# A change to a kernel

A Trainium2 kernel in raw Bass. Each change is traced through the code before it is run; then its result is given, and at the end why.

## The inputs

From the reference program:

~~~python
D_MODEL = 1024
BATCH = 1
SEQ = 1024
DEPTH = 2
DEC_BATCH = 8
DEC_SEQ = 8
PAST_LEN = 8192
PAGE_SIZE = 128
N_EVEN = (DEPTH + 1) // 2
N_ODD = DEPTH // 2
HEAD_DIM = 64
SB_HEADS = 8
SB_WIDTH = SB_HEADS * HEAD_DIM
SB_BLOCK = 128
SSM_WIDTH = D_MODEL // 2
SSM_GROUP = 16
SSM_GROUPS = SSM_WIDTH // SSM_GROUP
SSM_STATE = 64
DIL_PATTERNS = ((128, 1), (512, 4), (2048, 16))
DIL_HEADS = 4
DIL_WIDTH = DIL_HEADS * HEAD_DIM
DIL_BLOCK = 128
ML_HEADS = 4
ML_HEAD_DIM = 128
ML_WIDTH = ML_HEADS * ML_HEAD_DIM
ML_CHUNK = 64
D_FF = 4 * D_MODEL
ROPE_THETA = 10000.0
LN_EPS = 1e-5
DN_ALPHA = (2 * DEPTH) ** 0.25
DN_BETA = (8 * DEPTH) ** -0.25
EVEN_IN = 3 * SB_WIDTH + SSM_WIDTH
EVEN_OUT = SB_WIDTH + SSM_WIDTH
ODD_IN = 3 * len(DIL_PATTERNS) * DIL_WIDTH + 4 * ML_WIDTH + 2 * ML_HEADS
ODD_OUT = DIL_WIDTH + ML_WIDTH
kernel_name = "hybrid_sb_s5_dilated_mlstm_step"
~~~

The reference program's inputs, by name, type and shape:

~~~text
x_prompt: float32 [1, 1024, 1024]
x_sample: float32 [8, 8, 1024]
cache_sb_kv: float32 [1, 640, 128, 2, 8, 64]
state_ssm: float32 [1, 8, 2, 32, 64]
cache_dil0_kv: float32 [1, 8, 128, 2, 4, 64]
cache_dil1_kv: float32 [1, 8, 512, 2, 4, 64]
cache_dil2_kv: float32 [1, 8, 2048, 2, 4, 64]
state_mlstm_c: float32 [1, 8, 4, 128, 128]
state_mlstm_n: float32 [1, 8, 4, 128]
state_mlstm_m: float32 [1, 8, 4]
page_table: int32 [8, 64]
w_in_even: float32 [1, 1024, 2048]
w_out_even: float32 [1, 1024, 1024]
sb_bias: float32 [1, 8]
ssm_lambda_re: float32 [1, 32, 64]
ssm_lambda_im: float32 [1, 32, 64]
ssm_log_dt: float32 [1, 32]
ssm_b_re: float32 [1, 32, 64, 16]
ssm_b_im: float32 [1, 32, 64, 16]
ssm_c_re: float32 [1, 32, 16, 64]
ssm_c_im: float32 [1, 32, 16, 64]
ssm_d: float32 [1, 32, 16]
ssm_w_glu: float32 [1, 512, 512]
w_in_odd: float32 [1, 1024, 4360]
w_out_odd: float32 [1, 768, 1024]
mlstm_b_if: float32 [1, 2, 4]
ln_mix_g: float32 [2, 1024]
ln_mix_b: float32 [2, 1024]
ln_ffn_g: float32 [2, 1024]
ln_ffn_b: float32 [2, 1024]
ffn_w1: float32 [2, 1024, 4096]
ffn_w2: float32 [2, 4096, 1024]
~~~

## The kernel

This version passes the check below. Parts that the changes do not touch are left out, as marked.

~~~python
from contextlib import ExitStack
import numpy as np
import concourse.bass as bass
import concourse.mybir as mybir
F32 = mybir.dt.float32
I32 = mybir.dt.int32
F32R = mybir.dt.float32r
ALU = mybir.AluOpType
ACT = mybir.ActivationFunctionType
AX = mybir.AxisListType
P = 128
SEQ = 1024
DB, DS = 8, 8
NSMP = DB * DS
NT = SEQ + NSMP
D = 1024
KD = D // P
TT = 9
# ... lines 19 to 22 left out
SBH, HD = 8, 64
PAGE, NPAGES = 128, 64
# ... lines 25 to 46 left out
def load_exp_and_ln(nc):
    nc.scalar.add_instruction(mybir.InstLoadActFuncSet(name=nc.get_next_instruction_name(), act_func_set_id=EXP_AND_LN,
                                                       engine=mybir.EngineType.Activation, ins=[], outs=[]))
class Chain:
    def __init__(self, eng, sem, base=0):
        self.eng, self.sem, self.n, self.base = eng, sem, 0, base
    def __call__(self, ins):
        self.n += 1
        ins.then_inc(self.sem, 1)
# ... lines 56 to 71 left out
def norm_and_turn(K, tag, gain=None, bias=None, outs=None, parts=None):
# ... lines 73 to 75 left out
    with ExitStack() as ctx:
        sb = lambda name, shape: ctx.enter_context(nc.sbuf_tensor(f"{tag}_{name}", shape, F32))
# ... lines 78 to 84 left out
        with nc.Block() as block:
# ... lines 86 to 96 left out
            def _(v):
# ... lines 98 to 105 left out
                def normalise(t):
# ... lines 107 to 109 left out
                    v.tensor_scalar(K.x[0:r, t, :], K.x[0:r, t, :], agg[0:r, t, 0:1], rstd[0:r, t:t + 1],
                                    ALU.subtract, ALU.mult).then_inc(centred, 1)
# ... lines 112 to 115 left out
                def copy_out(t):
                    r = rows_of(t)
                    if low is not None:
                        for h in range(2):
                            v.wait_ge(high, 2 * t + h + 1)
                            f, cols = slice(4 * h, 4 * h + 4), slice(t * P, t * P + r)
                            v.tensor_tensor(low[:, f, cols], banks[(2 * t + h) % 4][:, :, 0:r], high_part[:, f, cols].bitcast(F32), ALU.subtract).then_inc(copied[h], 1)
# ... lines 123 to 176 left out
def project_even(K, T):
    nc, io = K.nc, K.io
    w_in = io["w_in_even"][0].rearrange("(k p) n -> p k n", p=P)
    with ExitStack() as ctx:
# ... lines 181 to 195 left out
        last = {s: max(i for i, u in enumerate(units) if u[0] == s) + 1 for s in range(4)}
# ... lines 197 to 211 left out
        with nc.Block() as block:
            @block.sync
            def _(sp):
                for s, (col, _) in enumerate(SLABS[:2]):
                    sp.dma_start(slab[s][:, :, :], w_in[:, :, col:col + 512]).then_inc(w_loaded[s], 16)
                for s in (2, 3):
                    sp.wait_ge(done, last[s - 2])
                    sp.dma_start(slab[s - 2][:, :, :], w_in[:, :, SLABS[s][0]:SLABS[s][0] + 512]).then_inc(w_loaded[s - 2], 16)
                for t in range(TT):
# ... lines 221 to 223 left out
                    for kind, src in (("kn", kn[0:r, t % 2, :]), ("v", T["v"][0:r, t, :])):
                        which, n = nth[(1, kind, t, 0, 512)]
                        sp.wait_ge(copied[which], n)
                        sp.dma_start(rows[:, 0 if kind == "kn" else 1, :], src).then_inc(
# ... lines 228 to 261 left out
def stick_prompt(K, T):
# ... lines 263 to 265 left out
    with ExitStack() as ctx:
        sb = lambda name, shape: ctx.enter_context(nc.sbuf_tensor("sp_" + name, shape, F32))
# ... lines 268 to 277 left out
        with nc.Block() as block:
# ... lines 279 to 360 left out
            def _(g):
                step = Chain(g, pool)
                g.wait_ge(loaded, 48)
                for u in range(NU):
                    ke = (units[u][1] + 1) * P
                    g.wait_ge(summed, u + 1)
                    step(g.tensor_tensor(z[:, u % 3, 0:ke], z[:, u % 3, 0:ke], l[:, u % 3, 0:ke], ALU.subtract))
# ... lines 368 to 394 left out
ROWS = SBH * DS
def stick_sample(K, T):
# ... lines 397 to 400 left out
    with ExitStack() as ctx:
        sb = lambda name, shape, dt=F32: ctx.enter_context(nc.sbuf_tensor("ss_" + name, shape, dt))
        more = sb("kv", [P, 2, 4, 2 * HW])
# ... lines 404 to 407 left out
        table = sb("table", [1, DB * NPAGES], I32)
        bias, cap, ones, carry, carry0 = sb("bias", [P, 1]), sb("cap", [P, 1]), sb("ones", [P, 1]), sb("carry", [P, 1]), sb("carry0", [P, 4])
        mask, zn, ln_, wnT = sb("mask", [P, 2, 4, NSMP]), sb("zn", [P, 4, NSMP]), sb("ln", [P, 4, NSMP]), sb("wnT", [NSMP, 4, P])
        newacc, hmask, sel, om = sb("newacc", [P, 4, HW]), sb("hmask", [P, HW]), sb("sel", [P, 2 * DS]), sb("om", [P, HW])
# ... lines 412 to 421 left out
        with nc.Block() as block:
            @block.sync
            def _(sp):
                sp.dma_start(table[:, :], io["page_table"].rearrange("b n -> (b n)").rearrange("(a n) -> a n", a=1)).then_inc(S["tab"], 16)
                for half in range(2):
                    for h in range(SBH):
                        p = half * ROWS + h * DS
                        sp.dma_start(bias[p:p + DS, :], io["sb_bias"][0, h:h + 1].partition_broadcast(DS)).then_inc(S["ld"], 16)
# ... lines 430 to 434 left out
                with sp.Fori(0, DB // 2) as i:
                    for s in range(STEPS):
                        sp.wait_ge(S["pv_done"], i * STEPS + s + 1)
                        for j in range(4):
                            at = (j // 2) * NPAGES + NPAGES - 2 - 2 * s + j % 2
                            page = sp.value_load(table[0:1, bass.ds(i * (2 * NPAGES) + at, 1)], min_val=0, max_val=n_pool - 1)
                            sp.dma_start(kv[s % 4][:, j, :], cache[bass.ds(page, 1), :, :]).then_inc(kv_loaded[s % 4][j // 2], 16)
            @block.tensor
            def _(pe):
# ... lines 444 to 463 left out
                with pe.Fori(0, DB // 2) as i:
# ... lines 465 to 514 left out
                    for c in range(4):
                        mm = pe.matmul(wb[:, 256 + c * 2 * DS:256 + (c + 1) * 2 * DS], om[:, c * P:(c + 1) * P], sel[:, :],
# ... lines 517 to 519 left out
            def _(v):
# ... lines 521 to 524 left out
                for j in range(4):
                    for hh in range(2):
                        lo, at = HD * hh, (2 * j + hh) * DS
                        v.tensor_copy(qbd[lo:lo + HD, :, j, at:at + DS],
# ... lines 529 to 543 left out
                step(v.tensor_tensor(flat(zn[:, :, :]), flat(zn[:, :, :]), flat(ln_[:, :, :]), ALU.subtract))
# ... lines 545 to 555 left out
                with v.Fori(0, DB // 2) as i:
# ... lines 557 to 590 left out
                    v.tensor_copy(K.xT[:, 0:4, bass.ds(SEQ + i * (2 * DS), 2 * DS)],
                                  wb[:, 256:256 + 8 * DS].rearrange("p (a b) -> p a b", a=4)).then_inc(S["out"], 1)
            @block.gpsimd
            def _(g):
                g.sem_inc(S["arg"], 2)
                with g.Fori(0, DB // 2) as i:
                    for s in range(STEPS):
                        g.wait_ge(S["summed"], i * STEPS + s + 1)
                        g.tensor_tensor(z[:, s % 2, :], z[:, s % 2, :], l[:, s % 2, :], ALU.subtract).then_inc(S["arg"], 1)
# ... lines 600 to 639 left out
SJ = SG * SS // P
TC = 128
# ... lines 642 to 648 left out
def state_space(K, T):
    nc, io = K.nc, K.io
    uT = T["uT"]
    with ExitStack() as ctx:
        sb = lambda name, shape, dt=F32: ctx.enter_context(nc.sbuf_tensor("s5_" + name, shape, dt))
# ... lines 654 to 657 left out
        cT = bpad
        cn = sb("cn", [P, 2, 4, 2, SS])
        E = sb("E", [P, 2, SJ, TC])
        tmp = sb("tmp", [P, 2, SJ * TC // 2])
# ... lines 662 to 665 left out
        with nc.Block() as block:
            @block.sync
            def _(sp):
                flat = lambda n: io[n][0].rearrange("g p -> (g p)").rearrange("(j p) -> p j", p=P)
                with nc.allow_non_contiguous_dma(reason="small"):
                    sp.dma_start(lam[:, 0, :], flat("ssm_lambda_re"), allow_slow_non_contiguous=True).then_inc(ld, 16)
                    sp.dma_start(lam[:, 1, :], flat("ssm_lambda_im"), allow_slow_non_contiguous=True).then_inc(ld, 16)
                    for half in range(2):
                        src = io["ssm_log_dt"][0].rearrange("(j a) -> a j", a=2)[half]
                        sp.dma_start(ldt[half * SS:(half + 1) * SS, :], src.partition_broadcast(SS), allow_slow_non_contiguous=True).then_inc(ld, 16)
# ... lines 676 to 684 left out
            (dt, lrdt, th, n_, red, mag, sn, cs_, ar, ai, den, rden, am1, t0, t1, gr, gi, ab) = (cf[:, k, :] for k in range(18))
# ... lines 686 to 695 left out
            def _(v):
# ... lines 697 to 727 left out
                tt(gr, t0, rden, ALU.mult)
                tt(t0, ai, lr, ALU.mult)
                tt(t1, am1, li, ALU.mult)
                tt(t0, t0, t1, ALU.subtract)
                tt(gi, t0, rden, ALU.mult)
                wide = lambda c: c.unsqueeze(2).to_broadcast([P, SJ, SC])
                tt(bb[:, 0], bn[:, 0], wide(gr), ALU.mult)
                tt(tmpb[:, :, :], bn[:, 1], wide(gi), ALU.mult)
                tt(bb[:, 0], bb[:, 0], tmpb[:, :, :], ALU.subtract)
                tt(bb[:, 1], bn[:, 1], wide(gr), ALU.mult)
                tt(tmpb[:, :, :], bn[:, 0], wide(gi), ALU.mult)
                tt(bb[:, 1], bb[:, 1], tmpb[:, :, :], ALU.add)
                step(v.memset(K.x[:, 0:4, :].rearrange("p a b -> p (a b)"), 0.0))
                for r in range(2):
                    for half in range(2):
                        lo = half * SS
                        for jj in range(4):
                            at = 32 * jj + SC * half
                            v.tensor_copy(bpad[lo:lo + SS, r, jj::4, at:at + SC], bb[lo:lo + SS, r, jj::4, :]).then_inc(own, 1)
                            step.n += 1
                v.wait_ge(own, step.n)
                v.sem_inc(pt, 100)
                step(v.tensor_copy(E[:, 0, :, 0:1], cs_.unsqueeze(2)))
                step(v.tensor_copy(E[:, 1, :, 0:1], sn.unsqueeze(2)))
                m = 1
                while m < TC:
                    er, ei = E[:, 0, :, 0:m], E[:, 1, :, 0:m]
                    lr_, li_ = (E[:, r, :, m - 1:m].to_broadcast([P, SJ, m]) for r in range(2))
                    ta, tb = (tmp[:, q, 0:SJ * m].rearrange("p (j m) -> p j m", j=SJ) for q in range(2))
                    tt(ta, er, lr_, ALU.mult)
                    tt(tb, ei, li_, ALU.mult)
                    tt(E[:, 0, :, m:2 * m], ta, tb, ALU.subtract)
                    tt(ta, er, li_, ALU.mult)
                    tt(tb, ei, lr_, ALU.mult)
                    tt(E[:, 1, :, m:2 * m], ta, tb, ALU.add)
                    m *= 2
                for r in range(2):
                    for j in range(SJ // 4):
                        n = r * 4 + j
                        v.wait_ge(pc, n + 1)
                        step(v.tensor_copy(bT[:, r, 4 * j:4 * j + 4, :], stt[n][:, :, :]))
                step(v.memset(K.x[:, 0:4, :].rearrange("p a b -> p (a b)"), 0.0))
                v.sem_inc(pt, 1)
                for r in range(2):
                    v.wait_ge(pc, 9 + r)
                    for half in range(2):
                        lo = half * SS
                        for jj in range(4):
                            at = 32 * jj + SC * half
                            step(v.tensor_scalar(cT[lo:lo + SS, r, jj::4, at:at + SC], stt[r][lo:lo + SS, :, at:at + SC],
                                                 1.0 if r == 0 else -1.0, None, ALU.mult))
                v.wait_ge(pc, 11)
                for r in range(2):
                    step(v.tensor_copy(h0[:, r], stt[2][:, :, :].rearrange("p a b -> p (a b)")[:, 0:2 * SJ * DB]
                                       .rearrange("p (j b r) -> p r j b", b=DB, r=2)[:, r]))
            @block.tensor
            def _(pe):
                pe.wait_ge(pt, 100)
                for r in range(2):
                    for j in range(SJ // 4):
                        for c in range(4):
                            mm = pe.transpose(stt[r * 4 + j][:, c, :], bpad[:, r, 4 * j + c, :], K.ident[:, :])
                        mm.then_inc(pc, 1)
                pe.wait_ge(pt, 101)
                for r in range(2):
                    for q in range(4):
                        mm = pe.transpose(stt[r][:, q, :], cn[:, r, q].rearrange("p a b -> p (a b)"), K.ident[:, :])
                    mm.then_inc(pc, 1)
                for j in range(SJ):
                    mm = pe.transpose(stt[2][:, :, :].rearrange("p a b -> p (a b)")[:, j * 2 * DB:(j + 1) * 2 * DB], h0n[:, j, :],
                                      K.ident[0:2 * DB, 0:2 * DB])
                mm.then_inc(pc, 1)
        T.update(mag=cf[:, 5, :], bT=bT, cT=cT, E=E, ssm_d=ssm_d, h0=h0)
        state_space_scan(K, T, stt, ctx)
def state_space_scan(K, T, bank, ctx):
    nc, io = K.nc, K.io
    uT, mag, bT, cT, E = T["uT"], T["mag"], T["bT"], T["cT"], T["E"]
    JG = 4
    NCH, NJG = SEQ // TC, SJ // JG
    units = [(c, g) for c in range(NCH) for g in range(NJG)]
    NU = len(units)
# ... lines 809 to 822 stand in the diff
    xin = [[flat(bank[2 * s + r]) for r in range(2)] for s in range(2)]
    y_bank = [flat(bank[4]), flat(bank[5])]
    SU = NJG
    all_units = units + [(NCH, g) for g in range(NJG)]
    NA = len(all_units)
    def span(c):
        return (c * TC, TC) if c < NCH else (SEQ, NSMP)
    def table(r, g, c):
        e = E[:, r, g * JG:(g + 1) * JG, :]
        return e if c < NCH else e[:, :, 0:DS].unsqueeze(2).to_broadcast([P, JG, DB, DS])
    def view(ap2d, c):
        n = span(c)[1]
        a = ap2d[:, 0:JG * n].rearrange("p (j t) -> p j t", j=JG)
        return a if c < NCH else a.rearrange("p j (b t) -> p j b t", b=DB)
    with nc.Block() as block:
        @block.tensor
        def _(pe):
            def inputs(u):
                c, g = all_units[u]
                t0, n = span(c)
                if u >= 2:
                    pe.wait_ge(rot, u - 1)
                for r in range(2):
                    for jj in range(JG):
                        j = g * JG + jj
                        mm = pe.matmul(xin[u % 2][r][:, jj * n:(jj + 1) * n], bT[:, r, j, :], uT[:, g, t0:t0 + n],
                                       start=True, stop=True)
                mm.then_inc(proj, 1)
            def outputs(u):
# ... lines 852 to 863 stand in the diff
                    inputs(s)
                if s >= 2:
                    outputs(s - 2)
            pe.wait_ge(lastc, NU)
            for r in range(2):
                mm = pe.transpose(bank[6][0:SJ, r, :], last[:, r, :], K.ident[:, :])
            mm.then_inc(tsem, 1)
            pe.wait_ge(lastc, NA)
            for q in range(4):
                if q == 1:
                    pe.wait_ge(yc, NA)
                b = bank[7] if q == 0 else bank[q]
                for jj in range(4):
                    mm = pe.transpose(b[0:2 * DB, jj, :], hs_last[:, 4 * q + jj].rearrange("p b r -> p (b r)"), K.ident[:, :])
                mm.then_inc(tsem, 1)
        @block.vector
        def _(v):
            step = Chain(v, dv)
            def rotate_in(u):
                c, g = all_units[u]
                n = JG * span(c)[1]
                v.wait_ge(proj, u + 1)
                if u >= 2:
                    v.wait_ge(scn, u - 1)
                ir, ii = view(xin[u % 2][0], c), view(xin[u % 2][1], c)
                er, ei = table(0, g, c), table(1, g, c)
                o_r, o_i, t = view(xr[:, u % 2, 0, :], c), view(xr[:, u % 2, 1, :], c), view(ta[:, :], c)
                v.tensor_tensor(o_r, ir, er, ALU.mult).then_inc(dv, 1)
                step.n += 1
                step(v.tensor_tensor(t, ii, ei, ALU.mult))
                step(v.tensor_tensor(o_r, o_r, t, ALU.add))
                v.tensor_tensor(o_i, ii, er, ALU.mult).then_inc(dv, 1)
                step.n += 1
                step(v.tensor_tensor(t, ir, ei, ALU.mult))
                v.tensor_tensor(o_i, o_i, t, ALU.subtract).then_inc(rot, 1)
                v.wait_ge(rot, u + 1)
            def scan(u):
                c, g = all_units[u]
                if u >= 2:
                    v.wait_ge(st, u - 1)
                if c < NCH:
                    if u >= NJG:
                        v.wait_ge(lastc, u - NJG + 1)
                    for r in range(2):
                        for jj in range(JG):
                            j = g * JG + jj
                            ins = v.tensor_tensor_scan(hg[:, u % 2, r, jj * TC:(jj + 1) * TC], mag[:, j:j + 1].to_broadcast([P, TC]),
                                                       xr[:, u % 2, r, jj * TC:(jj + 1) * TC],
                                                       0.0 if c == 0 else last[:, r, j:j + 1], ALU.mult, ALU.add)
                            if r == 1 and jj == JG - 1:
                                ins.then_inc(scn, 1)
                            else:
                                ins.then_inc(dv, 1)
                                step.n += 1
                    v.wait_ge(dv, step.n)
                else:
                    js = slice(g * JG, (g + 1) * JG)
                    for r in range(2):
                        first = view(xr[:, u % 2, r, :], c)[:, :, :, 0]
                        t = tg_s[:, :, :]
                        step(v.tensor_tensor(t, T["h0"][:, r, js, :], mag[:, js].unsqueeze(2).to_broadcast([P, JG, DB]), ALU.mult))
                        step(v.tensor_tensor(first, first, t, ALU.add))
                    step(v.tensor_copy(r0[:, :, :], mag[:, js].unsqueeze(2).to_broadcast([P, JG, NSMP])))
                    step(v.memset(r0[:, :, :].rearrange("p j (b t) -> p j b t", b=DB)[:, :, :, 0], 0.0))
                    n = JG * NSMP
                    for r in range(2):
                        ins = v.tensor_tensor_scan(hg[:, u % 2, r, 0:n], r0[:, :, :].rearrange("p a b -> p (a b)"), xr[:, u % 2, r, 0:n],
                                                   0.0, ALU.mult, ALU.add)
                        if r:
                            ins.then_inc(scn, 1)
# ... lines 934 to 939 stand in the diff
                v.wait_ge(yd, u + 1)
                v.scalar_tensor_tensor(K.xT[:, 4 + g, t0:t0 + n], uT[:, g, t0:t0 + n], T["ssm_d"][:, g:g + 1],
                                       y_bank[u % 2][:, 0:n], ALU.mult, ALU.add).then_inc(yc, 1)
            tg_s = ctx.enter_context(nc.sbuf_tensor("sc_tgs", [P, JG, DB], F32))
            for s in range(NA + 2):
                if s < NA:
                    rotate_in(s)
# ... lines 947 to 952 stand in the diff
                v.wait_ge(tsem, 2 + q)
                v.tensor_copy(outs[:, 4 * q:4 * q + 4, :], (bank[7] if q == 0 else bank[q])[0:2 * DB, :, :]).then_inc(osem, 1)
        @block.gpsimd
        def _(g_):
            step = Chain(g_, pl)
            for u in range(NA):
                c, g = all_units[u]
                n = span(c)[1]
                g_.wait_ge(scn, u + 1)
                if u >= 2:
# ... lines 963 to 983 stand in the diff
            sp.wait_ge(osem, 5)
            for r in range(2):
                sp.dma_start(io["ssm_prompt"][0, 0, r].rearrange("g p -> (g p)").rearrange("(j p) -> j p", p=P), outp[:, r, :]).then_inc(sto, 16)
            sp.dma_start(io["ssm_sample"][0].rearrange("b r g p -> (b r) (g p)"), outs[:, :, :].rearrange("r j p -> r (j p)")).then_inc(sto, 16)
            sp.wait_ge(sto, 48)
def gate_and_project(K, T):
    nc, io = K.nc, K.io
    with ExitStack() as ctx:
        sb = lambda name, shape: ctx.enter_context(nc.sbuf_tensor("gp_" + name, shape, F32))
        wg, sq, y = sb("wg", [P, 4, 512]), sb("sq", [P, 4, NT]), sb("y", [P, 4, NT])
        banks = [ctx.enter_context(nc.psum_tensor(f"gp_b{i}", [P, 512], F32)) for i in range(8)]
        ld, xs, gd, sg, gs, done, fin = (K.sem("gp_" + n) for n in ("ld", "xs", "gd", "sg", "gs", "done", "fin"))
        units = [(f, n0, nn) for f in range(4) for n0, nn in N_SLICES]
        with nc.Block() as block:
            @block.sync
            def _(sp):
                sp.dma_start(wg[:, :, :], io["ssm_w_glu"][0].rearrange("(k p) n -> p k n", p=P)).then_inc(ld, 16)
            @block.vector
            def _(v):
                step = Chain(v, K.sem("gp_dv"))
                for f in range(4):
                    g = K.xT[:, 4 + f, :]
                    step(v.tensor_tensor(sq[:, f, :], g, g, ALU.mult))
                    step(v.tensor_scalar(sq[:, f, :], sq[:, f, :], GELU_A, 1.0, ALU.mult, ALU.add))
                    v.tensor_tensor(sq[:, f, :], sq[:, f, :], g, ALU.mult).then_inc(xs, 1)
                for f in range(4):
                    v.wait_ge(sg, f + 1)
                    v.tensor_tensor(y[:, f, :], K.xT[:, 4 + f, :], sq[:, f, :], ALU.mult).then_inc(gd, 1)
                v.wait_ge(gd, 4)
                for i, (f, n0, nn) in enumerate(units):
                    v.wait_ge(gs, i + 1)
                    v.tensor_tensor(K.xT[:, 4 + f, n0:n0 + nn], y[:, f, n0:n0 + nn], sq[:, f, n0:n0 + nn], ALU.mult).then_inc(fin, 1)
            @block.scalar
            def _(a):
                for f in range(4):
                    a.wait_ge(xs, f + 1)
                    a.activation(sq[:, f, :], sq[:, f, :], ACT.Sigmoid, scale=float(GELU_B)).then_inc(sg, 1)
                a.wait_ge(gd, 4)
                for i, (f, n0, nn) in enumerate(units):
                    a.wait_ge(done, i + 1)
                    a.activation(sq[:, f, n0:n0 + nn], banks[i % 8][:, 0:nn], ACT.Sigmoid).then_inc(gs, 1)
            @block.tensor
            def _(pe):
                pe.wait_ge(ld, 16)
                pe.wait_ge(gd, 4)
                for i, (f, n0, nn) in enumerate(units):
                    if i >= 8:
                        pe.wait_ge(gs, i - 7)
                    for k in range(4):
                        mm = pe.matmul(banks[i % 8][:, 0:nn], wg[:, k, f * P:(f + 1) * P], y[:, k, n0:n0 + nn],
                                       start=(k == 0), stop=(k == 3))
                    mm.then_inc(done, 1)
def project_out(K, tag, w_out, kt, reload):
    nc, io = K.nc, K.io
    with ExitStack() as ctx:
        w = ctx.enter_context(nc.sbuf_tensor(tag + "_w", [P, kt, D], F32))
        banks = [ctx.enter_context(nc.psum_tensor(f"{tag}_b{i}", [P, 512], F32)) for i in range(8)]
        x_loaded = [K.sem(f"{tag}_x{t}") for t in range(TT)] if reload else None
        w_loaded, done, added = K.sem(tag + "_wl"), K.sem(tag + "_dn"), K.sem(tag + "_ad")
        with nc.Block() as block:
            @block.sync
            def _(sp):
                sp.dma_start(w[:, :, :], w_out.rearrange("(k p) n -> p k n", p=P)).then_inc(w_loaded, 16)
                if reload:
                    for t in range(TT):
                        src = io["x_prompt"][0, t * P:(t + 1) * P, :] if t < TT - 1 else io["x_sample"].rearrange("b s d -> (b s) d")
                        sp.dma_start(K.x[0:rows_of(t), t, :], src).then_inc(x_loaded[t], 16)
            @block.tensor
            def _(pe):
                pe.wait_ge(w_loaded, 16)
                for u in range(2 * TT):
                    t, r = u // 2, rows_of(u // 2)
                    if u >= 8:
                        pe.wait_ge(added, u - 7)
                    for k in range(kt):
                        mm = pe.matmul(banks[u % 8][0:r, :], K.xT[:, k, t * P:t * P + r], w[:, k, (u % 2) * 512:(u % 2 + 1) * 512],
                                       start=(k == 0), stop=(k == kt - 1))
                    mm.then_inc(done, 1)
            @block.vector
            def _(v):
# ... lines 1064 to 1072 left out
NTP = TT * P
THIRDS = [(0, 364), (364, 364), (728, 360)]
def feed_forward(K, tag, layer, xH, xL):
# ... lines 1076 to 1078 left out
    KF = FC // P
# ... lines 1080 to 1082 left out
    with ExitStack() as ctx:
        sb = lambda name, shape, dt=F32: ctx.enter_context(nc.sbuf_tensor(f"{tag}_{name}", shape, dt))
# ... lines 1085 to 1088 left out
        hh, hl = (sb(n, [P, 2, KF, NTP], F32R) for n in ("hh", "hl"))
# ... lines 1090 to 1092 left out
        up, relu, squared, h_high, h_split, down, added, scaled, padded = (
            K.sem(f"{tag}_{n}") for n in ("up", "relu", "sq", "hh", "hl", "dn", "add", "scl", "pad"))
        w1_high, w2_high, w1_split, w2_split = (K.sem(f"{tag}_{n}") for n in ("w1h", "w2h", "w1s", "w2s"))
        def steps(body, last):
            def run(eng):
# ... lines 1098 to 1102 left out
                if last:
                    last(NFC // 2 - 1, 2)
# ... lines 1105 to 1108 left out
        with nc.Block() as block:
            @block.sync
            def _(sp):
# ... lines 1112 to 1127 left out
                def last(i, c):
                    sp.wait_ge(w2_split, count(i, c, 1, -1))
                    load_w2(i, c - 1)
                steps(body, last)(sp)
            @block.tensor
            def _(pe):
# ... lines 1134 to 1148 left out
                def go_down(i, c):
# ... lines 1150 to 1152 left out
                    for u in range(DOWN):
                        ts, cs = slice(u // 2 * P, (u // 2 + 1) * P), slice(u % 2 * 512, (u % 2 + 1) * 512)
                        pe.wait_ge(added, count(i, c, DOWN, u + 1))
                        products(dn_b[(c * DOWN + u) % 4][:, :],
                                 [((hh[:, s, k, ts], hl[:, s, k, ts]), (w2h[:, k, cs], w2l[:, k, cs])) for k in range(KF)]).then_inc(down, 1)
# ... lines 1158 to 1164 left out
            def _(a):
# ... lines 1166 to 1174 left out
                def body(i, c):
                    if not first(i, c):
                        high_w2(i, c - 1, count(i, c, 32, 16))
                    for u in range(UP + 1):
# ... lines 1179 to 1184 left out
                        if u >= 1:
# ... lines 1186 to 1189 left out
                            a.activation(hh[:, c % 2, f, n0:n0 + nn], h[:, (u - 1) % HSLOTS, 0:nn], ACT.Copy).then_inc(h_high, 1)
# ... lines 1191 to 1194 left out
            def _(g):
                def body(i, c):
                    for u in range(UP):
                        f, (n0, nn) = u // 3, THIRDS[u % 3]
                        g.wait_ge(h_high, count(i, c, UP, u + 1))
                        g.tensor_tensor(hl[:, c % 2, f, n0:n0 + nn], h[:, u % HSLOTS, 0:nn],
                                        hh[:, c % 2, f, n0:n0 + nn].bitcast(F32), ALU.subtract).then_inc(h_split, 1)
                steps(body, None)(g)
            @block.vector
            def _(v):
                v.memset(h[:, 0, 0:P], 0.0).then_inc(scaled, 1)
                v.wait_ge(scaled, 1)
                for part in (hh, hl):
                    v.tensor_copy(part[:, :, :, NT:NTP], h[:, 0, 0:NTP - NT].unsqueeze(1).unsqueeze(1).to_broadcast([P, 2, KF, NTP - NT])).then_inc(padded, 1)
# ... lines 1209 to 1213 left out
                def low_w(high_done, low, high, done, i, c):
                    v.wait_ge(high_done, count(i, c, 1, 1))
                    v.tensor_tensor(flat(low[:, :, :]), raw[:, :], flat(high[:, :, :]).bitcast(F32), ALU.subtract).then_inc(done, 1)
# ... lines 1217 to 1237 left out
                def last(i, c):
                    low_w(w2_high, w2l, w2h, w2_split, i, c - 1)
                    add(i, c - 1, range(DOWN))
                steps(body, last)(v)
# ... lines 1242 to 1250 left out
    step = tile_step(g)
    r, at = t * P // (SEQ // step), t * P % (SEQ // step)
    return slice(at * step + r, (at + P - 1) * step + r + 1, step)
def dilated_project(K, G, g):
# ... lines 1255 to 1259 left out
    with ExitStack() as ctx:
        sb = lambda name, shape: ctx.enter_context(nc.sbuf_tensor(tag + name, shape, F32))
# ... lines 1262 to 1282 left out
        with nc.Block() as block:
            @block.sync
            def _(sp):
                sp.dma_start(w[:, :, :], w_in).then_inc(ld, 16)
                sp.dma_start(rope[:, :, :, :], io["c_rope"][g]).then_inc(ld, 16)
                for t in range(TT):
                    for part, dst in stores(t):
                        sp.wait_ge(rotated, t + 1)
                        sp.dma_start(dst[:, 0, :], qk[part, t % 2, DW:2 * DW]).then_inc(k_stored[t % 2], 16)
                        sp.wait_ge(v_copied, t + 1)
                        sp.dma_start(dst[:, 1, :], vd[part, t, :]).then_inc(v_stored, 16)
# ... lines 1294 to 1327 left out
            def _(v):
                v.wait_ge(ld, 32)
                for t in range(TT):
# ... lines 1331 to 1335 left out
                    for n, dst in ((0, a_), (1, b_)):
                        ins = v.tensor_tensor(dst[0:r, t % 2, :].rearrange("p (h x) -> p h x", x=HD // 2), halves,
                                              rope[0:r, t, n, :].unsqueeze(1).to_broadcast([r, 4 * DILH, HD // 2]), ALU.mult)
                    ins.then_inc(products, 1)
            @block.gpsimd
            def _(p):
                for t in range(TT):
# ... lines 1343 to 1350 left out
                    p.tensor_tensor(o[:, :, 0], a4[:, :, 0], b4[:, :, 1], ALU.subtract)
# ... lines 1352 to 1365 left out
def dilated_prompt(K, G, g):
# ... lines 1367 to 1370 left out
    before = [tile_tokens(g, t).start >= tile_step(g) for t in range(NTL)]
    with ExitStack() as ctx:
        sb = lambda name, shape: ctx.enter_context(nc.sbuf_tensor(tag + name, shape, F32))
# ... lines 1374 to 1382 left out
        with nc.Block() as block:
# ... lines 1384 to 1426 left out
            def _(v):
                step = Chain(v, dv)
                v.wait_ge(ld, 16)
                for t in range(NTL + 1):
                    if t < NTL:
# ... lines 1432 to 1436 left out
                        v.scalar_tensor_tensor(zt, z_b[t % 2][:, :, lo:], HD ** -0.5,
                                               mask[:, lo:].unsqueeze(1).to_broadcast([P, DILH, 2 * P - lo]),
# ... lines 1439 to 1441 left out
                        step(v.tensor_tensor(zt, zt, m[:, t % 2, :].unsqueeze(2).to_broadcast([P, DILH, 2 * P - lo]), ALU.subtract))
                        v.sem_inc(m_ready, 1)
                    if t >= 1:
# ... lines 1445 to 1448 left out
                        v.tensor_tensor(z[:, u % 2, :, lo:], z[:, u % 2, :, lo:],
                                        rl[:, u % 2, :].unsqueeze(2).to_broadcast([P, DILH, 2 * P - lo]), ALU.mult).then_inc(probs, 1)
# ... lines 1451 to 1456 left out
            def _(a):
                load_exp_and_ln(nc)
                for t in range(NTL + 2):
# ... lines 1460 to 1473 left out
                    if t < NTL:
# ... lines 1475 to 1478 left out
                        for h in range(DILH):
                            ins = a.activation(z[:, t % 2, h, lo:], z[:, t % 2, h, lo:], ACT.Exp, accum_out=l[:, t % 2, h:h + 1])
                        ins.then_inc(exps, 1)
def dilated_sample(K, G, g):
# ... lines 1483 to 1486 left out
    C = min(dil, DS)
    NQ = DS // C
    NK = P + NSMP
    rows = io[f"cache_dil{g}_kv"][0].rearrange("b (n r) s h d -> b n r s (h d)", r=dil)
    scratch = nc.dram_tensor(tag + "q", (NSMP, DW), F32, kind="Internal").ap()
    with ExitStack() as ctx:
        sb = lambda name, shape: ctx.enter_context(nc.sbuf_tensor(tag + name, shape, F32))
        kc, qb, prod = sb("kc", [P, 3, C, DW]), sb("qb", [P, 2, DS * DW]), sb("prod", [P, 2, DS * DW])
        s_ = sb("s", [P, DB, DS, DILH])
# ... lines 1496 to 1505 left out
        ld, q_out, mult, red, pe1, dv, e_, lg, pe2, pc, pe3, oc, fin, pe0 = (
            K.sem(tag + n) for n in ("ld", "qo", "mu", "red", "pe1", "dv", "e", "lg", "pe2", "pc", "pe3", "oc", "fin", "pe0"))
        kl, ql = [K.sem(f"{tag}kl{i}") for i in range(3)], [K.sem(f"{tag}ql{i}") for i in range(2)]
        with nc.Block() as block:
            @block.sync
            def _(sp):
                sp.dma_start(scratch, qs[:, :]).then_inc(q_out, 16)
                sp.dma_start(mask[:, :], io["c_dmask"][g]).then_inc(ld, 16)
                for n in range(2 * DB):
# ... lines 1515 to 1521 left out
                    if n < DB:
# ... lines 1523 to 1526 left out
                        src = scratch[b * DS:(b + 1) * DS, :].rearrange("s e -> (s e)")
                        sp.dma_start(qb[:, n % 2, :], src.partition_broadcast(P)).then_inc(ql[n % 2], 16)
            @block.gpsimd
            def _(p):
                for b in range(DB):
# ... lines 1532 to 1536 left out
                    p.tensor_tensor(q4(prod), q4(qb), kc[:, b % 3].unsqueeze(1).to_broadcast([P, NQ, C, DW]), ALU.mult).then_inc(mult, 1)
            @block.tensor
            def _(pe):
# ... lines 1540 to 1560 left out
                for b in range(DB):
                    n = DB + b
                    pe.wait_ge(kl[n % 3], 16 * (n // 3 + 1))
                    for c in range(C):
                        for pair in range(2):
                            at = slice(b * DS + c, (b + 1) * DS, C)
# ... lines 1567 to 1570 left out
            def _(v):
# ... lines 1572 to 1579 left out
                wide = lambda x, n: x.unsqueeze(2).to_broadcast([NSMP, DILH, n])
                for half in range(2):
                    v.scalar_tensor_tensor(z[:, 2 * half:2 * half + 2, P:NK], n_b[half][:, :, :], HD ** -0.5,
                                           mask[:, P:NK].unsqueeze(1).to_broadcast([NSMP, 2, NSMP]), ALU.mult, ALU.add)
                step(v.scalar_tensor_tensor(z[:, :, 0:P], c_b[:, :, :], HD ** -0.5, mask[:, 0:P].unsqueeze(1).to_broadcast([NSMP, DILH, P]),
                                            ALU.mult, ALU.add))
                step(v.tensor_reduce(m[:, :], z[:, :, :], AX.X, ALU.max))
                step(v.tensor_tensor(z[:, :, :], z[:, :, :], wide(m[:, :], NK), ALU.subtract))
# ... lines 1588 to 1598 left out
            def _(a):
                load_exp_and_ln(nc)
                a.wait_ge(dv, 3)
                for h in range(DILH):
                    ins = a.activation(z[:, h, :], z[:, h, :], ACT.Exp, accum_out=l[:, h:h + 1])
                ins.then_inc(e_, 1)
# ... lines 1605 to 1613 left out
def dilated_combine(K, G):
    nc, io = K.nc, K.io
    oT, lse, cT = G["oT"], G["lseT"], G["cT"]
    with ExitStack() as ctx:
        sb = lambda name, shape: ctx.enter_context(nc.sbuf_tensor("dc_" + name, shape, F32))
# ... lines 1619 to 1622 left out
        with nc.Block() as block:
# ... lines 1624 to 1627 left out
            def _(v):
# ... lines 1629 to 1631 left out
                for g in range(3):
                    step(v.tensor_tensor(lse[g][:, :], lse[g][:, :], mx[:, :], ALU.subtract))
# ... lines 1634 to 1640 left out
                for i, (pair, n0, nn) in enumerate(units):
                    v.wait_ge(br, i + 1)
                    b = [banks[3 * (i % 2) + g] for g in range(3)]
                    c = cT[:, pair, n0:n0 + nn]
# ... lines 1645 to 1664 left out
MH, MD = 4, 128
# ... lines 1666 to 1669 left out
def mlstm_rows(K, G):
# ... lines 1671 to 1673 left out
    with ExitStack() as ctx:
        sb = lambda name, shape: ctx.enter_context(nc.sbuf_tensor("mr_" + name, shape, F32))
        wif, bif, selh = sb("wif", [P, KD, 2, MH]), sb("bif", [MH, 2]), sb("selh", [MH, MH, P])
        reset, x, l, B, g_, d0 = (sb(n, [MH, NT]) for n in ("reset", "x", "l", "B", "g", "d0"))
        gs, before, end_m, ends, one, m_out, wo = (sb(n, [MH, NSMP]) for n in ("gs", "bf", "em", "ends", "one", "mo", "wo"))
# ... lines 1679 to 1682 left out
        def chunks(ap, n):
            return (ap[:, 0:SEQ].rearrange("p (c t) -> p c t", t=P), ap[:, SEQ:NT].rearrange("p (c t) -> p c t", t=DS))[n]
        with nc.Block() as block:
# ... lines 1686 to 1714 left out
            def _(v):
# ... lines 1716 to 1728 left out
                step(v.tensor_tensor_scan(B[:, :], reset[:, :], x[:, :], 0.0, ALU.mult, ALU.subtract))
                for n, (n0, nn) in enumerate(N_SLICES):
                    step(v.scalar_tensor_tensor(g_[:, n0:n0 + nn], banks[n][0:MH, 0:nn], bif[:, 0:1], B[:, n0:n0 + nn], ALU.add, ALU.subtract))
                step(v.tensor_copy(d0[:, P:SEQ:P], B[:, P - 1:SEQ - P:P]))
                step(v.tensor_tensor_scan(Mrow[:, 0:SEQ], d0[:, 0:SEQ], g_[:, 0:SEQ], 0.0, ALU.add, ALU.max))
                step(v.memset(d0[:, SEQ:NT:DS], NEG))
                step(v.tensor_copy(gs[:, :], g_[:, SEQ:NT]))
                step(v.tensor_tensor(gs[:, ::DS], gs[:, ::DS], before[:, NCK:NE], ALU.max))
                step(v.tensor_tensor_scan(Mrow[:, SEQ:NT], d0[:, SEQ:NT], gs[:, :], 0.0, ALU.add, ALU.max))
                for dst, src in ((end_m, Mrow), (ends, B)):
                    step(v.tensor_copy(dst[:, 0:NCK], src[:, P - 1:SEQ:P]))
                    step(v.tensor_copy(dst[:, NCK:NE], src[:, SEQ + DS - 1:NT:DS]))
# ... lines 1741 to 1744 left out
                step(v.tensor_tensor(wo[:, 0:NE], before[:, 0:NE], end_m[:, 0:NE], ALU.subtract))
                for n, (c0, c1, w) in enumerate(((0, NCK, P), (NCK, NE, DS))):
                    wide = lambda ap: ap[:, c0:c1].unsqueeze(2).to_broadcast([MH, c1 - c0, w])
                    step(v.tensor_tensor(chunks(x, n), wide(before), chunks(Mrow, n), ALU.subtract))
                    step(v.tensor_tensor(chunks(d0, n), chunks(g_, n), wide(end_m), ALU.subtract))
# ... lines 1750 to 1760 left out
            def _(a):
# ... lines 1762 to 1767 left out
                a.activation(R[0:MH, :], g_[:, :], ACT.Copy).then_inc(ac, 1)
# ... lines 1769 to 1772 left out
def mlstm_project(K, G):
# ... lines 1774 to 1780 left out
    which = [0 if u[1] == "g" or i % 2 == 0 else 1 for i, u in enumerate(units)]
    nth = [sum(1 for j in range(i + 1) if which[j] == which[i]) for i in range(len(units))]
    last = [max(i for i, u in enumerate(units) if u[0] == s) + 1 for s in range(4)]
    upto = lambda w, kind: max(nth[i] for i, u in enumerate(units) if u[1] == kind and which[i] == w)
    with ExitStack() as ctx:
# ... lines 1786 to 1798 left out
        with nc.Block() as block:
            @block.sync
            def _(sp):
                for s, (_, col) in enumerate(SLABS):
                    if s >= 2:
                        sp.wait_ge(done, last[s - 2])
# ... lines 1805 to 1854 left out
def mlstm_prompt(K, G):
# ... lines 1856 to 1859 left out
    W = MD + 1
    with ExitStack() as ctx:
        sb = lambda name, shape: ctx.enter_context(nc.sbuf_tensor("mc_" + name, shape, F32))
        CT, selh, mask = sb("CT", [P, MH, W]), sb("selh", [MH, MH, P]), sb("mask", [P, P])
        e, pT, kw, hg = (sb(n, [P, 2, P]) for n in ("e", "pT", "kw", "hg"))
# ... lines 1865 to 1870 left out
        ld, sc, ex, er, pr, nd, hr, ht, hc, kwr, ud, cu, dv, fin, c_done, sto, c0 = (
            K.sem("mc_" + n) for n in ("ld", "sc", "ex", "er", "pr", "nd", "hr", "ht", "hc", "kw", "ud", "cu", "dv", "fin", "cd", "sto", "c0"))
        masked = K.sem("mc_masked")
        with nc.Block() as block:
# ... lines 1875 to 1883 left out
            def _(pe):
# ... lines 1885 to 1892 left out
                def values(u):
                    c, h = units[u]
                    t = slice(c * P, (c + 1) * P)
                    if u >= 2:
                        pe.wait_ge(er, u - 1)
# ... lines 1898 to 1907 left out
                def turn(u):
# ... lines 1909 to 1911 left out
                    pe.transpose(h_b[u % 2][:, :], hg[:, u % 2, :], K.ident[:, :]).then_inc(ht, 1)
# ... lines 1913 to 1927 left out
            def _(v):
# ... lines 1929 to 1942 left out
                def outputs(u):
# ... lines 1944 to 1947 left out
                    v.tensor_tensor(n, n, n_b[u % 2][:, 0, :], ALU.add).then_inc(er, 1)
                    v.wait_ge(er, u + 1)
# ... lines 1950 to 1958 left out
                    v.scalar_tensor_tensor(hg[:, u % 2, :], n[:, 0:MD], f, og[:, c, h * MD:(h + 1) * MD], ALU.mult, ALU.mult).then_inc(hr, 1)
# ... lines 1960 to 1984 left out
def mlstm_sample(K, G):
    nc, io = K.nc, K.io
    mqT, mkT, kn, ve, og, Mrow, cols, wold = (G[n] for n in ("mqT", "mkT", "kn", "ve", "og", "Mrow", "cols", "wold"))
    W, L = MD + 1, TT - 1
    with ExitStack() as ctx:
        sb = lambda name, shape: ctx.enter_context(nc.sbuf_tensor("ms_" + name, shape, F32))
# ... lines 1991 to 1994 left out
        e, pT, hg, nm, den = sb("e", [NSMP, NSMP]), sb("pT", [NSMP, NSMP]), sb("hg", [NSMP, P]), sb("nm", [NSMP, W]), sb("den", [NSMP, 2])
# ... lines 1996 to 2000 left out
        ld, tin, cin, sc, ms_, ex, pr, nd, ur, hr, ht, hc, pre, dv, to, co, sto, nin, kr, pd = (
            K.sem("ms_" + n) for n in ("ld", "tin", "cin", "sc", "ms", "ex", "pr", "nd", "ur", "hr", "ht", "hc", "pre", "dv",
                                       "to", "co", "sto", "nin", "kr", "pd"))
# ... lines 2004 to 2006 left out
        with nc.Block() as block:
# ... lines 2008 to 2027 left out
            def _(pe):
                pe.wait_ge(ld, 64)
                pe.transpose(h_b[:, 0:DB * MH], nraw[:, :], K.ident[0:DB * MH, 0:DB * MH]).then_inc(nin, 1)
                for h in range(MH):
# ... lines 2032 to 2061 left out
                    pe.transpose(h_b[:, 0:NSMP], hg[:, :], K.ident[0:NSMP, 0:NSMP]).then_inc(ht, 1)
# ... lines 2063 to 2071 left out
            def _(p):
# ... lines 2073 to 2075 left out
                for h in range(MH):
                    if h >= 1:
                        p.wait_ge(nd, h)
                    for b in range(DB):
                        ins = p.tensor_copy(qm[:, b, b * DS:(b + 1) * DS], mqT[:, h, SEQ + b * DS:SEQ + (b + 1) * DS])
                    ins.then_inc(pre, 1)
# ... lines 2082 to 2085 left out
                    p.tensor_tensor(kwm[:, :, :], kn[0:NSMP, L, h * MD:(h + 1) * MD].unsqueeze(1).to_broadcast([NSMP, DB, P]),
                                    wsm[:, :].unsqueeze(2).to_broadcast([NSMP, DB, P]), ALU.mult).then_inc(kr, 1)
# ... lines 2088 to 2112 left out
            def _(v):
                step = Chain(v, dv)
                v.wait_ge(ld, 64)
                for h in range(MH):
# ... lines 2117 to 2131 left out
                    v.scalar_tensor_tensor(hg[:, :], nm[:, 0:MD], f, og[0:NSMP, L, h * MD:(h + 1) * MD], ALU.mult, ALU.mult).then_inc(hr, 1)
                    c = CT[:, h % 2, :, :]
                    step(v.tensor_tensor(c, c, wold[:, h, NCK:NE].unsqueeze(2).to_broadcast([P, DB, W]), ALU.mult))
# ... lines 2135 to 2141 left out
def program(nc, io, stop=None):
    with ExitStack() as ctx:
# ... lines 2144 to 2148 left out
        with ExitStack() as even:
            uT = even.enter_context(nc.sbuf_tensor("uT", [P, 4, NT], F32))
            with ExitStack() as attn:
                T = {"uT": uT}
                T["qTs"] = even.enter_context(nc.sbuf_tensor("qTs", [P, 4, NSMP], F32))
                T["kTs"] = even.enter_context(nc.sbuf_tensor("kTs", [P, 4, NSMP], F32))
                T["vs"] = even.enter_context(nc.sbuf_tensor("vs", [NSMP, 512], F32))
                for n in ("qT", "kT"):
                    T[n] = attn.enter_context(nc.sbuf_tensor(n, [P, 4, NT], F32))
                T["v"] = attn.enter_context(nc.sbuf_tensor("v_sb", [P, TT, 512], F32))
# ... lines 2159 to 2189 left out
        G = {"cT": odd.enter_context(nc.sbuf_tensor("cT", [P, 2, NT], F32))}
# ... lines 2191 to 2201 left out
        if stop == "dil":
            debug(K, G["cT"][:, :, :])
# ... lines 2204 to 2228 left out
def keep_dilated(K, G):
    nc = K.nc
    done = K.sem("kd")
    with nc.Block() as block:
        @block.vector
        def _(v):
            v.tensor_copy(K.xT[:, 0:2, :], G["cT"][:, :, :]).then_inc(done, 1)
# ... lines 2236 to 2260 left out
def constants():
# ... lines 2262 to 2266 left out
    p, q = np.arange(P), np.arange(P) % DS
    key_b, key_j = np.arange(NSMP) // DS, np.arange(NSMP) % DS
    ok = np.stack([(key_b[None, :] == (2 * bp + p // ROWS)[:, None]) & (key_j[None, :] < q[:, None]) for bp in range(4)], 1)
    c["c_smask"] = np.stack([ok.astype(np.float32), np.where(ok, 0, NEG).astype(np.float32)])
    c["c_hmask"] = ((p % ROWS // DS)[:, None] == (np.arange(SBH * HD) // HD)[None, :]).astype(np.float32)
    c["c_sel"] = ((p // ROWS * DS + q)[:, None] == np.arange(2 * DS)[None, :]).astype(np.float32)
    inv = (10000.0 ** (-np.arange(0, HD, 2, dtype=np.float64) / HD)).astype(np.float32)
    rope = np.zeros((3, P, TT, 2, HD // 2), np.float32)
    for g, (_, dil) in enumerate(WINDOWS):
        step = tile_step(g)
        order = np.arange(SEQ).reshape(SEQ // step, step).T.reshape(-1)
        pos = np.zeros(TT * P, np.float32)
        pos[:SEQ], pos[SEQ:NT] = order, PAST + np.arange(NSMP) % DS
# ... lines 2280 to 2284 left out
    i, b = np.arange(NSMP) % DS, np.arange(NSMP) // DS
    dmask = []
    for _, dil in WINDOWS:
        cls = min(dil, DS)
# ... lines 2289 to 2294 left out
    reset[:, SEQ::DS] = 0
# ... lines 2296 to 2323 left out
~~~

## The check

Each version is built for the chip and then run in the instruction-level simulator with its race detector on. The run must end, and the outputs must be finite and agree with the reference within bounds. A version can fail by a data race, a semaphore race, a deadlock, NaN or inf, wrong values, a read of memory that it has not written, or a refusal by the build. The simulator fills memory that was never written with NaN and refuses most reads of bytes that still belong to an earlier tile.

## Change 1, to the kernel above

~~~diff
--- before.py
+++ after.py
@@ -809,14 +809,15 @@
     sb = lambda name, shape, dt=F32: ctx.enter_context(nc.sbuf_tensor("sc_" + name, shape, dt))
     xr = sb("xr", [P, 2, 2, JG * TC])
     hg = sb("hg", [P, 2, 2, JG * TC])
-    hh = sb("hh", [P, 2, 2, JG * TC])
-    ta, tg = sb("ta", [P, JG * TC]), sb("tg", [P, JG * TC])
+    hh = sb("hh", [P, 2, 4, JG * TC])
+    ta = sb("ta", [P, JG * TC])
     last = sb("last", [P, 2, SJ])
     r0 = sb("r0", [P, JG, NSMP])
     hs_last = sb("hsl", [P, SJ, DB, 2])
     outp = sb("outp", [SJ, 2, P])
     outs = sb("outs", [2 * DB, SJ, P])
     zs = K.sem
+    back = zs("sc_back")
     proj, rot, scn, st, yd, yc, dv, pl, lastc = (zs("sc_" + n) for n in ("proj", "rot", "scn", "st", "yd", "yc", "dv", "pl", "last"))
     tsem, osem, sto = zs("sc_t"), zs("sc_o"), zs("sc_sto")
     flat = lambda b: b[:, :, :].rearrange("p a b -> p (a b)")
@@ -852,12 +853,13 @@
                 c, g = all_units[u]
                 t0, n = span(c)
                 pe.wait_ge(st, u + 1)
+                pe.wait_ge(back, u + 1)
                 if u >= 2:
                     pe.wait_ge(yc, u - 1)
                 for jj in range(JG):
-                    for r in range(2):
-                        mm = pe.matmul(y_bank[u % 2][:, 0:n], cT[:, r, g * JG + jj, :], hh[:, u % 2, r, jj * n:(jj + 1) * n],
-                                       start=(jj == 0 and r == 0), stop=(jj == JG - 1 and r == 1))
+                    for q in range(4):
+                        mm = pe.matmul(y_bank[u % 2][:, 0:n], cT[:, q // 2, g * JG + jj, :], hh[:, u % 2, q, jj * n:(jj + 1) * n],
+                                       start=(jj == 0 and q == 0), stop=(jj == JG - 1 and q == 3))
                 mm.then_inc(yd, 1)
             for s in range(NA + 2):
                 if s < NA:
@@ -934,6 +936,11 @@
                             v.wait_ge(scn, u + 1)
                         else:
                             step(ins)
+            def rotate_back(u):
+                c, g = all_units[u]
+                v.wait_ge(scn, u + 1)
+                v.scalar_tensor_tensor(view(hh[:, u % 2, 1, :], c), view(hg[:, u % 2, 1, :], c), -1.0, table(1, g, c),
+                                       ALU.mult, ALU.mult).then_inc(back, 1)
             def keep(u):
                 c, g = all_units[u]
                 t0, n = span(c)
@@ -947,6 +954,8 @@
                     scan(s)
                 if s >= 2:
                     keep(s - 2)
+                if s < NA:
+                    rotate_back(s)
             v.wait_ge(tsem, 1)
             v.tensor_copy(outp[:, :, :], bank[6][0:SJ, 0:2, :]).then_inc(osem, 1)
             for q in range(4):
@@ -963,21 +972,21 @@
                     g_.wait_ge(yd, u - 1)
                 gr, gi = view(hg[:, u % 2, 0, :], c), view(hg[:, u % 2, 1, :], c)
                 er, ei = table(0, g, c), table(1, g, c)
-                o_r, o_i, t = view(hh[:, u % 2, 0, :], c), view(hh[:, u % 2, 1, :], c), view(tg[:, :], c)
-                step(g_.tensor_tensor(o_r, gr, er, ALU.mult))
-                step(g_.tensor_tensor(t, gi, ei, ALU.mult))
-                step(g_.tensor_tensor(o_r, o_r, t, ALU.subtract))
-                step(g_.tensor_tensor(o_i, gr, ei, ALU.mult))
-                step(g_.tensor_tensor(t, gi, er, ALU.mult))
-                step(g_.tensor_tensor(o_i, o_i, t, ALU.add))
+                part = [view(hh[:, u % 2, q, :], c) for q in range(4)]
+                g_.tensor_tensor(part[0], gr, er, ALU.mult).then_inc(pl, 1)
+                g_.tensor_tensor(part[2], gr, ei, ALU.mult).then_inc(pl, 1)
+                g_.tensor_tensor(part[3], gi, er, ALU.mult).then_inc(pl, 1)
+                g_.wait_ge(pl, step.n + 3)
+                step.n += 3
                 g_.sem_inc(st, 1)
+                g_.wait_ge(back, u + 1)
                 js = slice(g * JG, (g + 1) * JG)
                 for r in range(2):
-                    src = view(hh[:, u % 2, r, :], c)
+                    a, b = part[2 * r], part[2 * r + 1]
                     if c < NCH:
-                        step(g_.tensor_copy(last[:, r, js].unsqueeze(2), src[:, :, TC - 1:TC]))
+                        step(g_.tensor_tensor(last[:, r, js].unsqueeze(2), a[:, :, TC - 1:TC], b[:, :, TC - 1:TC], ALU.add))
                     else:
-                        step(g_.tensor_copy(hs_last[:, js, :, r].unsqueeze(3), src[:, :, :, DS - 1:DS]))
+                        step(g_.tensor_tensor(hs_last[:, js, :, r].unsqueeze(3), a[:, :, :, DS - 1:DS], b[:, :, :, DS - 1:DS], ALU.add))
                 g_.sem_inc(lastc, 1)
         @block.sync
         def _(sp):
~~~

### Trace

1. The diff, hunk by hunk.
- Allocation: `hh` grows from `[P, 2, 2, JG * TC]` to `[P, 2, 4, JG * TC]`, `tg` goes, and semaphore `back` is new.
- PE `outputs`: a second wait on `back`, and four matmuls per `jj` into `y_bank[u % 2]` instead of two.
- Vector: new `rotate_back(u)` writes `hh[:, u % 2, 1, :]` from `hg[:, u % 2, 1, :]` and `table(1, g, c)`, and increments `back`.
- Vector loop: `rotate_back(s)` is placed after `keep(s - 2)`.
- GpSimd: three products into parts 0, 2, 3, one wait on `pl`, then `st`, a wait on `back`, and adds of parts 0+1 and 2+3 into `last` or `hs_last`, then `lastc`.

2. Sizes. SJ = 2048/128 = 16, JG = 4, NJG = 4, NCH = 1024/128 = 8, NU = 32, NA = 36. `hh` goes from 2·2·512·4 = 8192 bytes to 16384 per partition, and `tg` frees 2048, so growth is 6144 bytes. The total rests on allocations left out, and cannot be formed. Of the large ones, K.xT 34 KiB and uT 17 KiB by NT = 1088, E 16 KiB, tmp 8 KiB, and xr, hg and `outs` 8 KiB each suggest nothing near 208 KiB.

3. Does the algebra hold? Before, o_r = gr·er − gi·ei and o_i = gr·ei + gi·er. Now part 0 = gr·er, part 1 = (gi·−1)·ei, part 2 = gr·ei, part 3 = gi·er. The matmul uses `cT[:, q // 2, ...]`, so q = 0, 1 take the real table and q = 2, 3 the imaginary one. The sums agree with the old products. `start` holds only for jj = 0, q = 0 and `stop` for jj = 3, q = 3: one group of 16 matmuls in one bank, n = 128 or 64 columns. Values and flags are right.

4. Are the operands legal? All of `hh`, `hg` and E are SBUF fp32. No GpSimd operand is in PSUM. For c = 8 the views are `[P, 4, 8, 8]` and the table broadcasts to the same shape. All four parts are written before PE reads them: parts 0, 2, 3 under `st`, part 1 under `back`.

5. The `pl` counting. At u = 0, step.n = 0: three increments, `g_.wait_ge(pl, 3)`, step.n = 3, then two chained adds reach 5. At u = 1 the wait is for 8, and at u = 35 it is for 178. Each wait needs every prior increment, so no different increment can satisfy it. `g_.sem_inc(st, 1)` follows this wait, so it truly announces completed products. Closed.

6. Does the new waiting form a cycle? Vector at s: `rotate_in(s)`, `scan(s)` with `st >= s - 1`, `keep(s - 2)` with `yd >= s - 1`, then `rotate_back(s)`. At s = 2, `yd >= 1` needs PE `outputs(0)`, which needs `st >= 1` and `back >= 1`; `rotate_back(0)` ran in trip 0. At s = 4 `scan(4)` waits `lastc >= 1`, needing GpSimd unit 0 and `back >= 1`, also long given. At s = 35 `yd >= 34` needs `back >= 34`, from trip 33. Trips 36 and 37 only keep. No cycle.

7. `hg` slot reuse. `scan(u)` overwrites `hg[:, u % 2]`. GpSimd's reads for unit u−2 are its three products, complete before `st` reaches u−1, which `scan(u)` awaits. Vector's own read in `rotate_back(u-2)` completes by `back >= u - 1`; PE waits that before `outputs(u-2)`. `scan(u)` itself stands before `keep(u-2)`, but the earlier read is Vector's own, and the `v.wait_ge(rot, u + 1)` that ends `rotate_in(u)`, on a later Vector instruction's increment, covers it. No cross-engine reader remains here.

8. `hh` reuse against PE. GpSimd writes parts 0, 2, 3 of unit u after `g_.wait_ge(yd, u - 1)`, so `outputs(u-2)` has ended. Vector writes part 1 after `keep(u - 2)`, whose `v.wait_ge(yd, u + 1)` evaluated with its argument gives `yd >= u - 1`. At u = 2 both have `yd >= 1`. PE's reads are closed on both sides.

9. `hh` reuse against GpSimd's tail adds. Does anything order GpSimd's read of part 1 in unit u−2 before Vector's write of part 1 in unit u? The read is `b = part[2 * r + 1]` with r = 0, at `b[:, :, TC - 1:TC]`. It is issued after `g_.sem_inc(st, 1)` and after `g_.wait_ge(back, u + 1)`, and its completion is published only through `pl` and `lastc`.
Take u = 2, slot 0. GpSimd unit 0: products, st = 1, waits `back >= 1`, reads `hh[:, 0, 1, ...]`, then lastc = 1. Vector trip 2: `rotate_in(2)` waits `proj >= 3` and `scn >= 1`; `scan(2)` waits `st >= 1`, and since u = 2 < NJG it has no `lastc` wait; `keep(0)` waits `yd >= 1`; `rotate_back(2)` waits `scn >= 3`, its own engine's increment, and writes `hh[:, 0, 1, :]`.

10. Indirect paths for the same pair. `yd = 1` comes from `outputs(0)`, which waited `st >= 1` and `back >= 1`; both can hold before GpSimd's adds of unit 0 start. `proj = 3` depends on `rot >= 1` only. PE waits on `lastc` only at its tail. A value st = 2 would imply the unit-0 adds are past, but Vector first asks for it in `scan(3)`, after the write. So for u = 2 no chain exists.

11. A middle and a last trip. At u = 10 (c = 2), `scan(10)` waits `lastc >= 7`, which covers units 0 to 6, not unit 8, whose part 1 in slot 0 is about to be overwritten. `st >= 9` covers only unit 8's products. At u = 35 the sample branch has no `lastc` wait at all, and unit 33's adds read all of b at t = 7. The same gap stands on every trip from u = 2. In the old code `hh` was written and tail-read by GpSimd alone, so this crossing is new. The bytes overlap: the write covers all 512 columns, the read columns 127, 255, 383, 511.

12. `last` and the other tails. `scan(u)` reads `last` for its group after `lastc >= u - 3`, which covers unit u−4, the same group one chunk back. GpSimd writes it after `scn >= u + 1`. Those pairs are ordered, as are the final transposes by `lastc` NU and NA.

13. Weighing. Algebra, operands, counts and progress hold. What is left is Vector's write of `hh[:, u % 2, 1, :]` beside GpSimd's read of that memory from unit u−2, unordered from u = 2 on. Usual timing may favour the reader, since PE work and more Vector work lie between, so values may well stay right; but the missing order is structural and does not depend on a rare branch. The forecast is a data race report on `hh`.

Verdict before the run: it fails with a data race (chance of passing: 8 in 100).

### Result

The version was refused by the build.

~~~text
AssertionError: scalar_tensor_tensor: in1 lowers to [[4096, 128], [128, 4], [0, 8], [1, 8]], which has 3 free dimensions of more than one element; the compiler back end takes at most two besides the partition dimension (contiguous dimensions merge: slice or rearrange the operand so that they do, or issue one scalar_tensor_tensor per outer index) (the compiler back end: "ScalarTensorTensor instruction requires 2D or 3D inputs")
  line 801, in state_space: state_space_scan(K, T, stt, ctx)
  line 881, in state_space_scan: @block.vector
  line 958, in _: rotate_back(s)
  line 942, in rotate_back: v.scalar_tensor_tensor(view(hh[:, u % 2, 1, :], c), view(hg[:, u % 2, 1, :], c), -1.0, table(1, g, c),
~~~

## Trying a fix

The build refuses operand in1 of the `scalar_tensor_tensor` in `rotate_back`. In [[4096, 128], [128, 4], [0, 8], [1, 8]], 4096 and 128 are the row of E and the partitions; the rest is `table(1, g, c)` for c = NCH: 4 blocks of stride 128, 8 repeated sequences, 8 steps. Stride 0 prevents merging, so three free dimensions remain where two are allowed. Step 4 checked shapes but missed this limit. Prompt units merge to 512 elements; the first sample unit, u = 32, is refused. The new Vector product set this off. One instruction per block leaves two free dimensions and keeps the product on Vector; only the fourth may raise `back`. The other printed call here, in `keep`, is flat. Steps 9 to 11 also stand: part 1 needs `lastc` at u - 1 before its overwrite.

~~~diff
--- before.py
+++ after.py
@@ -940,6 +940,15 @@
                 c, g = all_units[u]
                 v.wait_ge(scn, u + 1)
-                v.scalar_tensor_tensor(view(hh[:, u % 2, 1, :], c), view(hg[:, u % 2, 1, :], c), -1.0, table(1, g, c),
-                                       ALU.mult, ALU.mult).then_inc(back, 1)
+                if u >= 2:
+                    v.wait_ge(lastc, u - 1)
+                o, gi = view(hh[:, u % 2, 1, :], c), view(hg[:, u % 2, 1, :], c)
+                if c < NCH:
+                    ins = v.scalar_tensor_tensor(o, gi, -1.0, table(1, g, c), ALU.mult, ALU.mult)
+                else:
+                    for jj in range(JG):
+                        ins = v.scalar_tensor_tensor(o[:, jj], gi[:, jj], -1.0,
+                                                     E[:, 1, g * JG + jj, 0:DS].unsqueeze(1).to_broadcast([P, DB, DS]),
+                                                     ALU.mult, ALU.mult)
+                ins.then_inc(back, 1)
             def keep(u):
                 c, g = all_units[u]
~~~

Each sample instruction now has at most two free dimensions, and `back` still rises once per unit, after the last of the four. The `lastc` wait orders the tail adds of unit u - 2 before part 1 is overwritten. It adds no cycle: that unit needs `back` only at u - 1, given two trips earlier. Remaining risks are the left-out allocations with `hh` 6144 bytes larger net, and the detector's view of one increment covering four instructions. Chance of passing: 87 in 100.

The patched version passed the check.

The run confirms that the build takes the patched calls and that the check finds no race; it was not run on a chip. The patch cures the refusal. The `lastc` wait, which no run tested alone, supplies the order missing in step 9, and gives up the overlap of Vector's product with GpSimd's tail adds of unit u−2. A `lastc` wait in PE's `outputs` would also give it, through `keep`'s `yd` wait.

## Why change 1 failed

The build's message gives the deciding rule: a `scalar_tensor_tensor` operand may keep at most two free dimensions larger than one after contiguous ones merge. Before the change, only `tensor_tensor` took the sample table, in `rotate_in` and in the GpSimd products, and that instruction accepts the broadcast in the middle. The views of `hh` and `hg` are contiguous in both branches, so the sample table alone breaks the rule.

On a chip. The build refuses this version, so no program exists and nothing reaches a chip.

The trace in hindsight. Step 4 went wrong. It wrote "For c = 8 the views are `[P, 4, 8, 8]` and the table broadcasts to the same shape" and settled legality by memory and dtype. It never asked whether a shape that `tensor_tensor` takes suits `scalar_tensor_tensor` as well. The other printed `scalar_tensor_tensor` calls have operands of at most two free dimensions, such as `[P, DILH, 2 * P - lo]`. That contrast called for a check of the instruction's own limit.

Steps 9 to 11 describe a missing order that the code supports. The build stopped before any simulation of it, so no run showed a race report. Step 13 repeats the error of step 4 where it says that operands hold. Its ranking was wrong too, since a refusal by the build comes before any simulated race.

To carry over. When a change issues a `scalar_tensor_tensor`, whether new or in place of a `tensor_tensor`, write each operand as step and count pairs for every branch of its helper views, merge what is contiguous, and count the free dimensions of more than one element that are left: a broadcast in the middle blocks the merge, and this instruction takes two.
